# A change to a kernel

A Trainium2 kernel in raw Bass. Each change is traced through the code before it is run; then its result is given, and at the end why.

## The inputs

From the reference program:

~~~python
D_MODEL = 1024
BATCH = 1
SEQ = 256
DEPTH = 1
GRID_W = 64
NA_HEADS = 8
NA_HEAD_DIM = 64
NA_WIN_ROWS_MAX = 8
NA_WIN_COLS = 16
NA_WIDTH = NA_HEADS * NA_HEAD_DIM
MLA_HEADS = 8
MLA_Q_RANK = 256
MLA_KV_RANK = 128
MLA_NOPE_DIM = 64
MLA_ROPE_DIM = 32
MLA_V_DIM = 64
MLA_QK_DIM = MLA_NOPE_DIM + MLA_ROPE_DIM
MLA_WIDTH = MLA_HEADS * MLA_V_DIM
ROPE_THETA = 10000.0
ATTN_BLOCK = 128
IN_SPLITS = (NA_WIDTH, NA_WIDTH, NA_WIDTH, MLA_Q_RANK, MLA_KV_RANK, MLA_ROPE_DIM, D_MODEL, D_MODEL)
IN_COLS = 3 * NA_WIDTH + MLA_Q_RANK + MLA_KV_RANK + MLA_ROPE_DIM + 2 * D_MODEL
N_EXPERTS = 64
TOP_K = 8
N_GROUPS = 8
TOPK_GROUPS = 4
EXPERT_FF = 256
SHARED_FF = 256
ROUTED_SCALE = 2.5
MOE_CHUNK = 128
EPS = 1e-6
NEG_BIG = -1e30
DEPTH_2 = 2
CTX_LEN = 256
CHUNK = 128
A_HEADS = 4
A_HEAD_DIM = 128
A_W = A_HEADS * A_HEAD_DIM
B_GROUPS = 4
B_GROUP_DIM = 128
B_W = B_GROUPS * B_GROUP_DIM
AB_IN = 3 * A_W + 2 * B_W
AB_OUT = A_W + B_W
C_HEADS = 16
C_KV_HEADS = 4
C_HEAD_DIM = 64
def setup_inputs(seed=0):
    out = dict(first_inputs(seed))
    for name, value in second_inputs(seed + 1).items():
        if name != "x":
            out[name + "_2"] = value
    return out
def setup_inputs(seed=0):
    import zlib
    import numpy as np
    out = dict(_drawn_inputs(seed))
    spreads = {}
    factors = {'g_norm1': 8.0,
     'g_na_q': 8.0,
     'g_na_k': 8.0,
     'na_rpb': 8.0,
     'g_q_lat': 8.0,
     'w_uq': 3.748,
     'g_kv_lat': 8.0,
     'g_mla_q': 8.0,
     'g_mla_k': 8.0,
     'ctx_2': 4.189,
     'norm_g_2': 7.477,
     'ada_b_2': 3.0,
     'v_norm_g_2': 8.0,
     'spatial_b_2': 8.0,
     'sink_logit_2': 8.0,
     'final_g_2': 2.884}
    for name, (base, spread) in spreads.items():
        noise = np.random.default_rng([zlib.crc32(name.encode()), seed]).standard_normal(out[name].shape)
        drawn = base * np.exp(spread * noise) if base else spread * noise
        out[name] = __import__('jax').numpy.asarray(drawn.astype(out[name].dtype))
    for name, factor in factors.items():
        out[name] = (out[name] * factor).astype(out[name].dtype)
    return out
~~~

## The kernel

This version passes the check below. Parts that the changes do not touch are left out, as marked.

~~~python
from contextlib import ExitStack
import numpy as np
import concourse.bass as bass
from concourse import mybir
ALU = mybir.AluOpType
ACT = mybir.ActivationFunctionType
F32 = mybir.dt.float32
BF16 = mybir.dt.bfloat16
F32R = mybir.dt.float32r
I32 = mybir.dt.int32
U32 = mybir.dt.uint32
AXX = mybir.AxisListType.X
P = 128
# ... lines 14 to 34 left out
def units():
    pairs, quads, large, out = LARGE, LARGE + 24, 0, [("P", (E - 2, E - 1))]
    for k in KINDS_OF_UNITS[1:]:
# ... lines 38 to 40 left out
        elif k == "P":
# ... lines 42 to 77 left out
    kind = word.rstrip("0123456789")
# ... lines 79 to 103 left out
def build(nc, x_d, ctx_d, consts_d, consts2_d, vecs_d, pos_d, rpb_d, spat_d, router_d, slabs_d, exp_d, out_d):
    with ExitStack() as ctx:
# ... lines 106 to 108 left out
        def S(name):
            if name not in sems:
                sems[name] = ctx.enter_context(nc.semaphore(name))
            return sems[name]
# ... lines 113 to 125 left out
        ones = sb("ones", [P, P])
# ... lines 127 to 149 left out
        qm = ar(8192, 2048, 8, 256)
        km = ar(10240, 2048, 8, 256)
# ... lines 152 to 155 left out
        merged = qm
        sqt = ar(13312, 1024, 2, 512)
# ... lines 158 to 258 left out
        bank = [ctx.enter_context(nc.psum_tensor(f"bank{b}", [P, 512], F32)) for b in range(8)]
# ... lines 260 to 263 left out
        def full(eng, name):
            b, n = place[name]
            eng.wait_ge(psum_full[b], n + 1)
# ... lines 267 to 285 left out
        def mla_head(h):
            return dict(q=lambda t: qm[0:96, h, t * P:(t + 1) * P], k=[km[0:96, h, :]],
# ... lines 288 to 322 left out
        def _(pe):
            mmul = nc.tensor.matmul
            def open_group(name, b):
                if uses[b]:
                    pe.wait_ge(psum_done[b], uses[b])
                place[name] = (b, uses[b])
                uses[b] += 1
                return bank[b]
            def close_group(ins, name):
                ins.then_inc(psum_full[place[name][0]], 1)
# ... lines 333 to 384 left out
            def rms_sums(name, b, n_tok, tiles=KT, src=None, squared=None):
                o = open_group(name, b)
                for k in range(tiles):
                    if squared:
                        pe.wait_ge(S(squared), k + 1)
                    mm = mmul(o[:, 0:n_tok], ones[:], hT[:, k, 0:n_tok] if src is None else src(k),
                              start=(k == 0), stop=(k == tiles - 1))
                close_group(mm, name)
            def two_sums(tag, name, b, side=0):
# ... lines 394 to 396 left out
                mmul(o[:, 0:T], ones[:], hT[:, 0, lo:hi], start=True, stop=False)
                pe.wait_ge(S(tag), KT)
                close_group(mmul(o[:, 0:T], ones[:], hT[:, KT - 1, lo:hi], start=False, stop=True), name)
# ... lines 400 to 532 left out
            def head_squares(j):
                pe.wait_ge(S("sq_qk"), j + 1)
                o = open_group(("qkn", j), 6 + j % 2)
                close_group(mmul(o[:, 0:256], cc("bones"), sqt[:, j % 2, 0:256], start=True, stop=True), ("qkn", j))
# ... lines 537 to 566 left out
                leave_to_vector(i)
            for t in range(2):
                o = open_group(("qk3", t), t)
                for k in range(KT):
                    mm = mmul(o[:, 0:256], w[:, k, t * P:(t + 1) * P], hT[:, k, 0:256], start=(k == 0), stop=(k == KT - 1))
                close_group(mm, ("qk3", t))
                head_squares(2 * t)
                head_squares(2 * t + 1)
            slab_end[n] = ("qk3", 1)
            _, n = take_slab(("in", 4))
            for i in (2, 3):
                leave_to_vector(i)
            for t in range(2):
                tok_tile(("vna0", t), n, t, 2 + t)
                head_squares(4 + 2 * t)
                head_squares(5 + 2 * t)
            slab_end[n] = ("vna0", 1)
            tok_tiles("vna1", ("in", 5), 2, [1, 2])
            for i in (4, 5):
                leave_to_vector(i)
            t_tiles("ql", ("in", 6), 2, [1, 2], 256)
            for i in (6, 7):
                leave_to_vector(i)
            w, n = take_slab(("in", 7))
            w = w.rearrange("p (k c) -> p k c", k=8)
            o = open_group("kvl", 3)
            for k in range(KT):
                mm = mmul(o[:, 0:256], w[:, k, 0:P], hT[:, k, 0:256], start=(k == 0), stop=(k == KT - 1))
            close_group(mm, "kvl")
            o = open_group("krot4", 4)
            for kk in range(2):
                for g in range(4):
                    mm = mmul(o[32 * g:32 * g + 32, 0:256], w[:, 4 * kk + g, P:P + 32], hT[:, 4 * kk + g, 0:256],
                              start=(kk == 0), stop=(kk == 1))
            close_group(mm, "krot4")
            slab_end[n] = "krot4"
            leave_to_vector(8)
            pe.wait_ge(S("sq_ql"), 2)
            rms_sums("sum_ql", 5, 256, tiles=2, src=lambda k: sqt[:, k, 0:256])
            pe.wait_ge(S("sq_kvl"), 1)
            rms_sums("sum_kvl", 6, 256, tiles=1, src=lambda k: sqt[:, k, 256:512])
            done(pe, "krot4")
            o = open_group("krot", 4)
            close_group(mmul(o[64:96, 0:256], cc("fold"), lat[:, 3, :], start=True, stop=True), "krot")
            def gate_tiles(s):
                t_tiles(f"gt{s}", ("in", 8 + s), 2, [1, 2], 256)
                for f in GATE_FILL[s]:
                    ada_slab(*f)
                for i in SIDE_SUMS.get(s, ()):
                    side_sum(i)
            pe.wait_ge(S("small_set"), 4)
            gate_tiles(0)
            leave_to_vector(9)
            pe.wait_ge(S("qln"), 2)
            w, n = take_slab(("uq", 0))
            w = w[:, 0:1536].rearrange("p (k c) -> p k c", k=2)
            for g in range(4):
                o = open_group(("uq", g), 1 + g % 2)
                for h in range(2):
                    for k in range(2):
                        mm = mmul(o[0:96, 256 * h:256 * h + 256], w[:, k, 96 * (2 * g + h):96 * (2 * g + h) + 96],
                                  lat[:, k, :], start=(k == 0), stop=(k == 1))
                close_group(mm, ("uq", g))
            slab_end[n] = ("uq", 3)
            pe.wait_ge(S("kvn"), 1)
            w, n = take_slab(("ukv", 0))
            for g in range(4):
                o = open_group(("uk", g), 1 + g % 2)
                for h in range(2):
                    mm = mmul(o[0:64, 256 * h:256 * h + 256], w[:, 64 * (2 * g + h):64 * (2 * g + h) + 64],
                              lat[:, 2, :], start=True, stop=True)
                close_group(mm, ("uk", g))
            for t in range(2):
                o = open_group(("uv", t), 1 + t % 2)
                close_group(mmul(o[:, :], lat[:, 2, t * P:(t + 1) * P], w[:, 512:1024], start=True, stop=True), ("uv", t))
            slab_end[n] = ("uv", 1)
            leave_to_vector(10)
            gate_tiles(1)
            leave_to_vector(11)
            for s in (2, 3, 4):
# ... lines 647 to 666 stand in the diff
            early_attention()
            done(pe, ("na", "o", 3))
            for half in range(2):
                wa, na = take_slab(("pna", half))
                wb, nb = take_slab(("pmla", half))
                for t in range(4):
                    d = 4 * half + t
                    for tag, w, y0, b in (("pn", wa, 0, 0), ("pm", wb, 4, 1)):
                        o = open_group((tag, d), b + 2 * (d % 2))
                        if tag == "pm" and d == 0:
                            done(pe, ("mla", "o", 2))
                            done(pe, ("mla", "o", 3))
                        for k in range(4):
                            mm = mmul(o[:, 0:256], w[:, 512 * k + P * t:512 * k + P * t + P], yT[:, y0 + k, :],
                                      start=(k == 0), stop=(k == 3))
                        close_group(mm, (tag, d))
                slab_end[na] = slab_end[nb] = ("pm", d)
                if half == 0:
                    two_sums("sq3c", "sum3c", 7, side=1)
            for s in range(4):
                w, n = take_slab(("out", s))
                w = w.rearrange("p (k c) -> p k c", k=8)
                for t in range(2):
                    d = 2 * s + t
                    o = open_group(("wo", d), 4 + t)
                    for k in range(KT):
                        if d == 0:
                            pe.wait_ge(S("merged"), k + 1)
                        mm = mmul(o[:, 0:256], w[:, k, t * P:(t + 1) * P], merged[:, k, :], start=(k == 0), stop=(k == KT - 1))
                    close_group(mm, ("wo", d))
                slab_end[n] = ("wo", 2 * s + 1)
            ada_slab(*LAST_FILL[0])
            two_sums("sq2", "sum2", 0)
            for f in LAST_FILL[1:]:
                ada_slab(*f)
            pe.wait_ge(S("router_in"), 16)
            o = open_group("rtT", 4)
            for k in range(KT):
                h_tile("h2", k)
                lo = 64 * (k % 2)
                mm = mmul(o[lo:lo + 64, 0:256], wr[:, k, :], hT[:, k, 0:256], start=(k < 2), stop=(k >= KT - 2))
            close_group(mm, "rtT")
            for g in range(2):
                o = open_group(("tk", g), 1 + g)
                for k in range(4):
                    mm = nc.tensor.transpose(o[:, P * k:P * k + P], hT[:, 4 * g + k, 0:P], cc("ident"))
                close_group(mm, ("tk", g))
            done(pe, "rtT")
            o = open_group("rt", 7)
            for t in range(TT):
                mm = mmul(o[:, 64 * t:64 * t + 64], rtS[:, t * P:(t + 1) * P], cc("fold64"), start=True, stop=True)
            close_group(mm, "rt")
            for g in range(2, 4):
                o = open_group(("tk", g), 3 + g % 2)
                for k in range(4):
                    mm = nc.tensor.transpose(o[:, P * k:P * k + P],
                                             hT[:, 4 * (g % 2) + k, (g // 2) * P:(g // 2) * P + P], cc("ident"))
                close_group(mm, ("tk", g))
            t_tiles("shg", ("shg", 0), 2, [0, 7], 256)
            pe.wait_ge(S("mask"), 1)
            o = open_group("pos", 5)
            mmul(o[:, 0:64], cc("tri"), mask[:, 0, :], start=True, stop=True)
            mmul(o[:, 64:128], ones[:], mask[:, 0, :], start=True, stop=False)
            mmul(o[:, 64:128], cc("tri"), mask[:, 1, :], start=False, stop=True)
            mmul(o[:, 128:192], ones[:], mask[:, 0, :], start=True, stop=False)
            mmul(o[:, 128:192], ones[:], mask[:, 1, :], start=False, stop=True)
            mmul(o[0:64, 192:193], mask[:, 0, :], ones[:, 0:1], start=True, stop=False)
            mm = mmul(o[0:64, 192:193], mask[:, 1, :], ones[:, 0:1], start=False, stop=True)
            close_group(mm, "pos")
            _, nu = take_slab(("shu", 0))
            def shu_part(t, b, ks):
                o = open_group(("shu", t), b) if ks[0] == 0 else bk(("shu", t))
                for k in ks:
                    mm = mmul(o[:, 0:256], eight(nu)[:, k, t * P:(t + 1) * P], hT[:, k, 0:256], start=(k == 0), stop=(k == KT - 1))
                if ks[-1] == KT - 1:
                    close_group(mm, ("shu", t))
            shu_part(0, 6, range(0, 4))
            def turn_by_expert(name, src):
                o = open_group(name, 2)
                for t in range(TT):
# ... lines 747 to 845 left out
            def context_step(m, kind, i, b):
# ... lines 847 to 861 left out
                if kind == "z":
                    if i == 0:
                        pe.wait_ge(S("first_in"), 16)
                    elif i == 4:
                        held[kind] = held["ahead"]
                        arrived(held[kind])
                    elif i % 2 == 0:
# ... lines 869 to 875 left out
                elif kind == "v":
# ... lines 877 to 881 left out
                elif kind == "fa":
# ... lines 883 to 886 left out
                elif kind == "fb":
# ... lines 888 to 1130 left out
            for t in range(TT):
                mmul(open_group(("sum5", t), 2 + t)[:, 0:1], hT[:, 0, P * t:P * t + P], ones[:, 0:1], start=True, stop=False)
            to_tokens(5)
            pe.wait_ge(S("sq5"), KT)
            for t in range(TT):
                close_group(mmul(bk(("sum5", t))[:, 0:1], hT[:, KT - 1, P * t:P * t + P], ones[:, 0:1], start=False, stop=True), ("sum5", t))
# ... lines 1137 to 1204 left out
        def _(pool):
# ... lines 1206 to 1208 left out
            g.memset(ones[:], 1.0).then_inc(S("ones_set"), 1)
# ... lines 1210 to 1215 left out
            for h in range(8):
                if h == 2:
                    pool.wait_ge(S("rope_tab"), 1)
                    for gg in range(4):
                        pool.wait_ge(S("q_turned"), gg + 1)
                        for hh in range(2):
                            v = qm[0:96, 2 * gg + hh, :]
# ... lines 1223 to 1257 left out
        def _(act):
# ... lines 1259 to 1265 left out
            act.dma_start(cs[:, 0:C_EARLY], consts_d[:, 0:C_EARLY]).then_inc(S("fold_in"), 16)
            act.wait_ge(S("vec_in"), 16)
            act.wait_ge(S("silc_zero"), 2)
            a.activation(silc[:, :, 15], vv("c"), ACT.Silu)
            a.activation(silc2[:, :, 22:24], vv("c2").rearrange("p (a b) -> p a b", a=8), ACT.Silu).then_inc(S("silu_c"), 1)
            act.wait_ge(S("x_in"), 16)
            for k in range(KT):
                a.activation(hT[:, k, 0:256], xT[:, 0, k, :], ACT.Square).then_inc(S("sq1"), 1)
            def ada_quarters(batch):
                full(act, (batch, "quarters"))
                before = dict(zip(FIRST_BATCHES[1:] + [1, 2, 3], FIRST_BATCHES + [1, 2])).get(batch)
                if before:
                    full(act, (before, "columns"))
                emptied(a.copy(quarters[:], bk((batch, "quarters"))[:, 0:256]), (batch, "quarters"))
            def root(n, src, tag, cols, parts=P):
                act.wait_ge(S(tag + "_ms"), n)
                a.activation(src[0:parts, 0:cols], src[0:parts, 0:cols], ACT.Sqrt).then_inc(S(tag + "_rt"), 1)
            root(1, rstd, "n1", 256)
            def square(tag, k, side=0):
                a.activation(hT[:, k, T * side:T * side + T], xT[:, side, k, :], ACT.Square).then_inc(S(tag), 1)
            def shift(tag, k, by, side=0):
                act.wait_ge(S(tag + "_scaled"), k + 1)
                v = hT[:, k, T * side:T * side + T]
                a.activation(v, v, ACT.Identity, bias=by).then_inc(S(tag), 1)
            def load_table(f):
                a.activation(mark2[0:1, 0:1], ones[0:1, 0:1], f)
            for i in range(4):
                ada_quarters(("first", i))
                if i == 3:
                    act.dma_start(cs[:, C_EARLY:C_W], consts_d[:, C_EARLY:C_W]).then_inc(S("const_in"), 16)
                    act.dma_start(stat[0:96, 0:256].bitcast(I32), pos_d).then_inc(S("const_in"), 16)
                    act.dma_start(ve[:, V_EARLY:V_W], vecs_d[:, V_EARLY:V_W]).then_inc(S("const_in"), 16)
                for k in (2 * i, 2 * i + 1):
                    shift("h1", k, mod1[:, k:k + 1])
            for r in range(2):
                src = bass.AP(rpb_d.tensor, (5 - r) * 31 - 48, [[1, 64], [15 * 31, 8], [1, RUN]])
                act.dma_start(braw[64 * r:64 * r + 64, :, :], src).then_inc(S("bias_in"), 16)
            for s in range(4):
                for t in range(2):
                    j = 2 * s + t
                    full(act, (f"qk{s}", t))
                    if j >= 2:
                        full(act, ("qkn", j - 2))
                    a.activation(sqt[:, j % 2, 0:256], bk((f"qk{s}", t))[:, 0:256], ACT.Square).then_inc(S("sq_qk"), 1)
                    emptied(a.copy(qk[:, j, :], bk((f"qk{s}", t))[:, 0:256]), (f"qk{s}", t))
            act.wait_ge(S("angle"), 1)
            a.activation(rope_s[0:96, :], angles[0:96, 3, :], ACT.Sin)
            a.activation(rope_c[0:96, :], angles[0:96, 4, :], ACT.Sin).then_inc(S("rope_tab"), 1)
            for s in range(2):
                for t in range(2):
                    full(act, (f"vna{s}", t))
                    emptied(a.copy(vna[:, t, 256 * s:256 * s + 256], bk((f"vna{s}", t))[:, 0:256]), (f"vna{s}", t))
            for t in range(2):
                full(act, ("ql", t))
                full(act, ("qkn", 6 + t))
                a.activation(sqt[:, t, 0:256], bk(("ql", t))[:, 0:256], ACT.Square).then_inc(S("sq_ql"), 1)
                emptied(a.copy(lat[:, t, :], bk(("ql", t))[:, 0:256]), ("ql", t))
            full(act, "kvl")
            a.activation(sqt[:, 0, 256:512], bk("kvl")[:, 0:256], ACT.Square).then_inc(S("sq_kvl"), 1)
            emptied(a.copy(lat[:, 2, :], bk("kvl")[:, 0:256]), "kvl")
            full(act, "krot4")
            emptied(a.copy(lat[:, 3, :], bk("krot4")[:, 0:256]), "krot4")
            full(act, "krot")
            emptied(a.copy(lat[64:96, 3, :], bk("krot")[64:96, 0:256]), "krot")
            root(1, stat, "lt", 512)
            root(2, pr[:, :, :].rearrange("p a b -> p (a b)"), "lt", 2048)
            act.dma_start(xT[:, 1, :, :], ctx_d).then_inc(S("ctx_in"), 16)
            def gate_tiles(s):
                for t in range(2):
                    full(act, (f"gt{s}", t))
                    emptied(a.activation(sgate[:, 2 * s + t, :], bk((f"gt{s}", t))[:, 0:256], ACT.Sigmoid), (f"gt{s}", t))
            gate_tiles(0)
            for gg in range(4):
                full(act, ("uq", gg))
                emptied(a.copy(qm[0:96, 2 * gg:2 * gg + 2, :].rearrange("p a b -> p (a b)"), bk(("uq", gg))[0:96, :]), ("uq", gg))
            for gg in range(4):
                full(act, ("uk", gg))
                emptied(a.copy(km[0:64, 2 * gg:2 * gg + 2, :].rearrange("p a b -> p (a b)"), bk(("uk", gg))[0:64, :]), ("uk", gg))
            for t in range(2):
                full(act, ("uv", t))
# ... lines 1346 to 1363 stand in the diff
            for s in (5, 6, 7):
                gate_tiles(s)
            ada_quarters(1)
            def exponents(kind, i):
                nk = KINDS[kind][2]
                for h in (2 * i, 2 * i + 1):
                    act.wait_ge(S(kind + "_negmax"), h + 1)
                    if kind == "c":
                        a.activation(att[:, h % 4, 6:8], att[:, h % 4, 2:4], ACT.Exp, bias=vv("sink", h, h + 1))
                    if kind == "mla":
                        full(act, ("na", "t", h + 4, 0) if h < 4 else ("mla", "t", h - 4, 0))
                    for t in range(TT):
                        o = probs(kind, h)[:, nk * t:nk * t + nk]
                        src = bk((kind, "s", h))[:, 256 * t:256 * t + 256] if kind == "mla" else o
                        ins = a.activation(o, src, ACT.Exp, bias=att[:, h % 4, 2 + t:3 + t],
                                           scale=rq[:, 2 * h + t:2 * h + t + 1] if kind == "mla" else 1.0,
                                           accum_out=att[:, h % 4, 4 + t:5 + t])
                    if kind == "mla":
                        emptied(ins, (kind, "s", h))
                    else:
                        ins.then_inc(S(kind + "_exp"), 1)
            def turned(kind, i):
                for h in (2 * i, 2 * i + 1):
                    for j in range(KINDS[kind][2] // 256):
                        full(act, (kind, "t", h, j))
                        emptied(a.copy(turned_at(kind, h)[:, 512 * j:512 * j + 512], bk((kind, "t", h, j))[:, :]), (kind, "t", h, j))
            exponents(*EARLY[0])
            exponents(*EARLY[1])
            for p in range(8):
                turned(*EARLY[p])
                if p < 6:
                    exponents(*EARLY[p + 2])
                if p == 3:
                    ada_quarters(2)
                    act.wait_ge(S("bias_made"), 2 * 8)
                    act.dma_start(wr, router_d).then_inc(S("router_in"), 16)
            act.wait_ge(S("ctx_in"), 16)
            act.wait_ge(S("m_ready"), 4)
            for k in range(KT):
                square("sq3c", k, side=1)
            root(1, rstd[:, T:2 * T], "n3c", T)
            for k in range(KT):
                done(act, ("wo", k))
                square("sq2", k)
            root(1, rstd, "n2", 256)
            load_table(ACT.Sigmoid)
            for k in range(KT):
                shift("h2", k, mod1[:, 24 + k:25 + k])
            full(act, "rtT")
            emptied(a.copy(rtS, bk("rtT")[:, 0:256]), "rtT")
            def first_part(gg):
                full(act, ("tk", gg))
                a.copy(halves[:, 0, gg // 2, 512 * (gg % 2):512 * (gg % 2) + 512], bk(("tk", gg))[:, :]).then_inc(S("part_a"), 1)
            first_part(0)
            first_part(1)
            full(act, "rt")
            emptied(a.activation(small[:, 0:128], bk("rt")[:, 0:128], ACT.Sigmoid), "rt")
            ada_quarters(3)
            first_part(2)
            first_part(3)
            for k in range(KT):
                act.wait_ge(S("h3c_scaled"), k + 1)
                v = hT[:, k, T:2 * T]
                a.activation(v, v, ACT.Identity, bias=mod2[:, k, 1:2], scale=gs[:, k, 1:2]).then_inc(S("h3c"), 1)
            for t in range(2):
                full(act, ("shg", t))
                emptied(a.activation(shg[:, t, :], bk(("shg", t))[:, 0:256], ACT.Silu), ("shg", t))
            def gathered(j, c):
                full(act, ("xg", j, c))
                to = xg3[:, (2 * j + c // 2) % 3, 2 * (c % 2):2 * (c % 2) + 2, :]
                if 2 * j == LAST:
                    emptied(a.copy(to[:, :, 0:P], bk(("xg", j, c))[:, :].rearrange("p (a b) -> p a b", a=2)[:, :, 0:P]), ("xg", j, c))
                else:
                    emptied(a.copy(to.rearrange("p a b -> p (a b)"), bk(("xg", j, c))[:, :]), ("xg", j, c))
            def context_out(kind, i):
                name = (kind + "c", i)
                if kind == "squares":
                    for k in range(KT):
                        done(act, ("oabc", k))
                        square("sq4c", k, side=1)
                elif kind == "sum":
                    root(1, rstd[:, T:2 * T], "n4c", T)
                    load_table(ACT.Silu)
                elif kind == "norm":
                    for k in range(4 * i, 4 * i + 4):
                        shift("h4c", k, mod2[:, 24 + k, 1:2], side=1)
                elif kind == "z":
                    full(act, name)
                    emptied(a.activation(z_c(i), bk(name)[:, 0:T], ACT.Silu if i // 4 in (1, 3) else ACT.Copy), name)
                elif kind == "v":
                    full(act, name)
                    emptied(a.copy(vtok_c[i % 2][:, 256 * (i // 2):256 * (i // 2) + 256], bk(name)[:, 0:256]), name)
                elif kind == "fa":
# ... lines 1457 to 1572 left out
        def _(dve):
# ... lines 1574 to 1710 left out
            for gg in range(4):
                done(dve, ("uq", gg))
                q = qm[64:96, 2 * gg:2 * gg + 2, :].rearrange("p a b -> p (a b)")
                v.stream_shuffle(out=turned(gg), in_=q, mask=HALVES).then_inc(S("q_turned"), 1)
            done(dve, "krot")
            t2 = sqt[64:96, 0, 0:256]
# ... lines 1717 to 1720 left out
            for gg in range(4):
# ... lines 1722 to 1725 left out
                q = qm[64:96, 2 * gg:2 * gg + 2, :].rearrange("p a b -> p (a b)")
                v.tensor_tensor(q, q, turned(gg), ALU.add).then_inc(S("m_in"), 1)
            for gg in range(4):
                done(dve, ("uk", gg))
                for h in range(2):
                    last = v.tensor_copy(km[64:96, 2 * gg + h, :], lat[64:96, 3, :])
                last.then_inc(S("m_in"), 1)
# ... lines 1733 to 1736 left out
            for gg in range(4):
                full(dve, ("msum", 4 + gg))
                emptied(v.tensor_scalar(mean_of(gg), bk(("msum", 4 + gg))[0:96, :].rearrange("p (a b) -> p a b", a=2),
                                        1.0 / 96, EPS, ALU.mult, ALU.add), ("msum", 4 + gg))
            done(dve, ("msum", 7))
            done(dve, ("msum", 6))
            signal("mk_ms")
            done(dve, "mq_sums")
# ... lines 1745 to 1749 left out
            for gg in range(4):
                r = mean_of(gg)
                link(v.reciprocal(r, r))
                o = km[0:96, 2 * gg:2 * gg + 2, :]
# ... lines 1754 to 1796 left out
            for d in range(8):
                full(dve, ("pn", d))
                full(dve, ("pm", d))
                t1, t2 = sqt[:, d % 2, 0:256], sqt[:, d % 2, 256:512]
# ... lines 1801 to 1944 left out
            def context_out(kind, i):
                if kind == "fold":
                    ada(3)
                elif kind == "z" and i < 4:
# ... lines 1949 to 1952 left out
                elif kind == "sum":
                    mean("n4c", "sum4c", side=1)
                elif kind == "norm":
# ... lines 1956 to 1961 left out
                elif kind == "o":
                    context_residual(i)
                elif kind == "fb":
# ... lines 1965 to 1967 left out
                elif kind == "sp":
# ... lines 1969 to 2024 left out
            def list_more(part):
# ... lines 2026 to 2032 left out
                elif part == 1:
                    largest((0, 1))
                elif part == 2:
                    largest((2, 3))
                elif part == 3:
# ... lines 2038 to 2241 left out
    for kind, ranks_of in UNITS:
# ... lines 2243 to 2310 left out
~~~

## The check

Each version is built for the chip and then run in the instruction-level simulator with its race detector on. The run must end, and the outputs must be finite and agree with the reference within bounds. A version can fail by a data race, a semaphore race, a deadlock, NaN or inf, wrong values, a read of memory that it has not written, or a refusal by the build. The simulator fills memory that was never written with NaN and refuses most reads of bytes that still belong to an earlier tile.

## Change 1, to the kernel above

~~~diff
--- before.py
+++ after.py
@@ -647,20 +647,18 @@
                 gate_tiles(s)
             o = open_group("mq_sums", 3)
             for g in range(4):
-                pe.wait_ge(S("sq_m"), g + 1)
+                pe.wait_ge(S("sq_m"), 2 * g + 1)
                 for h in range(2):
                     for t in range(TT):
                         c = 4 * g + 2 * h + t
-                        mm = mmul(o[:, c:c + 1], sqt[0:96, g % 2, 256 * h + P * t:256 * h + P * t + P], ones[0:96, 0:1],
+                        mm = mmul(o[:, c:c + 1], sqt[0:96, 0, 256 * h + P * t:256 * h + P * t + P], ones[0:96, 0:1],
                                   start=True, stop=True)
                 if g < 3:
                     mm.then_inc(S("mq_read"), 1)
                 else:
                     close_group(mm, "mq_sums")
-            for g in range(4, 8):
-                pe.wait_ge(S("sq_m"), g + 1)
-                o = open_group(("msum", g), 1 + g % 2)
-                close_group(mmul(o[0:96, :], ones[0:96, 0:96], sqt[0:96, g % 2, :], start=True, stop=True), ("msum", g))
+                pe.wait_ge(S("sq_m"), 2 * g + 2)
+                close_group(mmul(open_group(("msum", 4 + g), 1 + g % 2)[0:96, :], ones[0:96, 0:96], sqt[0:96, 1, :], start=True, stop=True), ("msum", 4 + g))
             for s in (5, 6, 7):
                 gate_tiles(s)
             pe.wait_ge(S("qk_ready"), 8)
@@ -1346,18 +1344,17 @@
                 emptied(a.copy(vm[:, t, :], bk(("uv", t))[:, :]), ("uv", t))
             for s in (1, 2, 3):
                 gate_tiles(s)
-            for gg in range(8):
-                if gg == 2:
-                    gate_tiles(4)
-                act.wait_ge(S("m_in"), gg + 1)
-                if 2 <= gg < 5:
-                    act.wait_ge(S("mq_read"), gg - 1)
-                elif gg == 5:
-                    full(act, "mq_sums")
-                elif gg > 5:
-                    full(act, ("msum", gg - 2))
-                v = (qm if gg < 4 else km)[0:96, 2 * (gg % 4):2 * (gg % 4) + 2, :].rearrange("p a b -> p (a b)")
-                a.activation(sqt[0:96, gg % 2, :], v, ACT.Square).then_inc(S("sq_m"), 1)
+            for gg in range(4):
+                for kind, src in ((0, qm), (1, km)):
+                    if gg == 1 and kind == 0:
+                        gate_tiles(4)
+                    act.wait_ge(S("m_in"), 4 * kind + gg + 1)
+                    if gg and kind == 0:
+                        act.wait_ge(S("mq_read"), gg)
+                    elif gg:
+                        full(act, ("msum", 3 + gg))
+                    a.activation(sqt[0:96, kind, :], src[0:96, 2 * gg:2 * gg + 2, :].rearrange("p a b -> p (a b)"), ACT.Square).then_inc(S("sq_m"), 1)
+            full(act, "mq_sums")
             act.wait_ge(S("small_set"), 1)
             emptied(a.activation(rq[:, 0:16], bk("mq_sums")[:, 0:16], ACT.Sqrt, bias=last_ms[:, 2:3], scale=1.0 / 96), "mq_sums")
             root(1, pT[:, :, :].rearrange("p a b -> p (a b)"), "mk", 2048, 96)
~~~

### Trace

1. The hunks in order.
- PE, query sums: the `sq_m` threshold goes from `g + 1` to `2 * g + 1`. The operand goes from `sqt[0:96, g % 2, ...]` to `sqt[0:96, 0, ...]`. Bank 3 and `mq_read` stay.
- PE, key sums: the separate loop over 4..7 is folded into the g loop. It has threshold `2 * g + 2`, operand `sqt[0:96, 1, :]`, names `("msum", 4 + g)` and banks `1 + g % 2`.
- ACT: eight squares are reordered to q0, k0, q1, k1, q2, k2, q3, k3. Queries go to `sqt` half 0, keys to half 1. The `m_in`, `mq_read` and `msum` waits are renumbered, `gate_tiles(4)` moves to just before q1, and `full(act, "mq_sums")` moves behind the loop.

2. The `sq_m` numbering. ACT increments once per square, so q0=1, k0=2, q1=3, k1=4, q2=5, k2=6, q3=7, k3=8. PE waits for 1 then 2 at g=0, 3 then 4 at g=1, 5 then 6 at g=2, 7 then 8 at g=3. Each odd value is the query square just needed and each even one the key square. In the printed lines only ACT increments it, so no other increment can satisfy a wait early.

3. Are the sources ready? DVE raises `m_in` once per `tensor_tensor(q, q, turned(gg), ALU.add)`, giving 1..4, then once per pair of `km[64:96, ...]` copies through `last.then_inc`, giving 5..8. ACT waits for `4 * kind + gg + 1`: q0 at 1, k0 at 5, q1 at 2 (already passed), k1 at 6, q3 at 4, k3 at 8. The rows `km[0:64]` were written by ACT itself in the `uk` copies. `done(dve, ("uk", gg))` comes before the DVE increment that ACT waits for, so those rows are ordered too. `qm[0:96]` is likewise complete at the query add.

4. Is half 0 of `sqt` overwritten while PE still reads it? For q1 ACT waits `mq_read` >= 1, for q2 >= 2, for q3 >= 3. PE increments on the last of four matmuls at g=0, 1, 2. The Trainium skill's TensorE page states that matmuls start and complete in program order, so that increment covers the three before it. q0 writes after `m_in` >= 1, exactly its old wait, which also preserves its position after the DVE temporary `t2 = sqt[64:96, 0, 0:256]`, set up before the add loop. Half 0 is safe.

5. Is half 1 overwritten early? k0 waits `m_in` >= 5; the old first writer of half 1 waited only for 2. For k1, `full(act, ("msum", 3 + gg))` is `msum 4`, the matmul that read k0. For k2 it is `msum 5`, for k3 `msum 6`. Each is closed by the very matmul reading the old half, so a full bank means the read ended. That suspicion closes as well.

6. PSUM groups now overlap in time: `mq_sums` stays open in bank 3 while `msum 4..6` run. Can a start clear another group's bits? `msum 4` and `6` use bank 1, `msum 5` and `7` use bank 2. The skill's PSUM page gives the zero region as one 2 KiB bank by written quadrants, so bank 3 is untouched. Inside bank 3 every matmul is `start=True, stop=True` on its own column and nothing accumulates. The bits being cleared leaves the data in place. In the Python, the inner call does not rebind `o`; at g=1 `o[:, c:c + 1]` is still bank 3. `open_group` is evaluated before the outer `mmul`, and `place` is set before `close_group` looks it up.

7. Does the move of `gate_tiles(4)` make a cycle? PE issues `gt4` in banks 1 and 2 before `mq_sums`, needing only `gt3` emptied, which ACT does in `for s in (1, 2, 3)`. At g=0 PE passes `sq_m` 1, increments `mq_read` to 1, passes `sq_m` 2, then `open_group(("msum", 4), 1)` waits until `gt4` tile 0 is emptied. ACT after k0 runs `gate_tiles(4)`, with only `full` of `gt4` in front of it. So PE proceeds. ACT next does q1 with `m_in` 2 and `mq_read` 1, both met. At g=1 bank 2 waits for `gt4` tile 1, emptied in the same call.
The new element is that `gt4` now waits behind `m_in` >= 5. The printed DVE lines before that value wait on `uq`, `krot` and `uk`, all emptied earlier on ACT. Lines 1717 to 1725 are partly left out; no printed line ties them to `gt4`.

8. The middle and last trips. At g=2 PE reopens bank 1 for `msum 6` and needs `msum 4` emptied. DVE reaches `full(dve, ("msum", 4 + gg))` after its eight `m_in` increments, none of which waits for a square in the printed lines. It empties `msum 4` once PE has closed it at g=0. At g=3 bank 2 needs `msum 5`, emptied on DVE's second trip. ACT's k3 waits for `msum 6`, which PE produces after `sq_m` 6, that is after k2. q3 waits only for `mq_read` 3, given in g=2 before `msum 6`. No cycle shows. Lines 1733 to 1736 stand between the copies and this loop and are not printed; they give no evidence of a wait on `mq_sums`.

9. After the loops. ACT's `full(act, "mq_sums")` is satisfied at g=3, where the `else` branch closes bank 3 before `msum 7`. The Sqrt then reads 16 columns, all written: c = 4g + 2h + t covers 0..15. While ACT reads bank 3, PE may write bank 2 for `msum 7`, a different bank, so there is no collision. DVE's `done(dve, "mq_sums")` follows its `msum` loop and `signal("mk_ms")`; ACT's emptying does not depend on DVE passing it. `root(1, pT..., "mk")` waits for `mk_ms`, signalled before that point. PE's later `gate_tiles(5)` opens bank 1 after `msum 6`, which DVE empties.

10. Values and later reuse. `msum 4 + g` holds the sums of key pair g, the pair DVE reads through `mean_of(gg)`, as before. Query columns still map to head 2g + h, token tile t. Later DVE writes to `sqt` follow `full(dve, ("pn", d))`, a PE product issued after all these reads. Operands start at partition 0 with 96 rows, and a bank output of 512 fp32 is one bank: legal.

11. Weighing. The riskiest new accesses are k1..k3 rewriting half 1 of `sqt`, closed by `full(act, ("msum", 3 + gg))`, and the later emptying of `gt4`, closed by its place right after k0 with no dependence on PE's blocked `msum 4`. What remains open is an unprinted line that counts `sq_m` in the old order. The forecast is that the version passes.

Verdict before the run: it passes the check (chance of passing: 88 in 100).

### Result

The version passed the check. It also gave the right result on a Trainium2 chip.

## Why change 1 passed

A near version failed with a data race:

~~~text
PsumBankConflict: PSUM bank conflict (core 0): DVE READ(bank1) and the earlier PE WRITE(bank1) both use PSUM bank 1, partitions 0-31, and nothing orders them: the earlier instruction is PE instruction #367 and engine DVE is only synchronized with PE instructions through #363.
Prior Instruction I-583 :  PE Matmult out=[dt.float32@bank1_set+7:[[512, 128], [1, 1]]] in=[dt.float32@ones_set:[[128, 96], [1, 1]], dt.float32@arena_set+13696:[[14848, 96], [1, 128]]] start_tensor_calc=True stop_tensor_calc=True tile_size=(128, 128) tile_position=(0, 0)  update:S[mq_read]++1
[cut]
~~~

From that version to this one:

~~~diff
--- before.py
+++ after.py
@@ -659,6 +659,5 @@
                     close_group(mm, "mq_sums")
                 pe.wait_ge(S("sq_m"), 2 * g + 2)
-                o = open_group(("msum", 4 + g), 1 + g % 2)
-                close_group(mmul(o[0:96, :], ones[0:96, 0:96], sqt[0:96, 1, :], start=True, stop=True), ("msum", 4 + g))
+                close_group(mmul(open_group(("msum", 4 + g), 1 + g % 2)[0:96, :], ones[0:96, 0:96], sqt[0:96, 1, :], start=True, stop=True), ("msum", 4 + g))
             for s in (5, 6, 7):
                 gate_tiles(s)
~~~

The easiest break was the Python name `o`. `o = open_group("mq_sums", 3)` is set once, and every trip's `mmul(o[:, c:c + 1], ...)` must still mean bank 3. Folding the key sums into that loop with their own `o = open_group(...)` line kept would rebind `o`. The passing line instead passes `open_group(("msum", 4 + g), 1 + g % 2)` inline.

The near version assigned `o = open_group(("msum", 4 + g), 1 + g % 2)`. At g=1, `o` was then bank 1. The message fits exactly: column 7 is c = 4·1 + 2·1 + 1, the input offset 13696 is 13312 + 256 + 128, and the update is `mq_read`. PE #367 is four instructions after #363, which is likely the matmul closing `("msum", 4)`; the message says that DVE is synchronized with PE only through #363. The PSUM page states the rule that two engines must be kept apart by bank and quadrant.

The reordered squares also hold. Half 0 of `sqt` is rewritten only after `act.wait_ge(S("mq_read"), gg)`, and half 1 only after `full(act, ("msum", 3 + gg))`. `gate_tiles(4)` empties banks 1 and 2 before q1, so PE's `msum` 4 and 5 can open.

The trace in hindsight. Step 6 decided it: "the inner call does not rebind `o`; at g=1 `o[:, c:c + 1]` is still bank 3", which is the very line in which the near version differs. Steps 4 and 5 close the buffer reuse, and steps 7 and 8 the cycles.

Step 7 is false in saying `gt4` is issued "needing only `gt3` emptied": PE's `gate_tiles` also passes the slab `("in", 8 + s)` to `t_tiles`, whose matmuls need it, and, between gates, runs `ada_slab` and `side_sum`; all three bodies are left out.

Steps 7 and 8 rested partly on left-out DVE lines (1717 to 1720, 1722 to 1725, 1733 to 1736), and step 11 left open an unprinted count of `sq_m`. The pass settles these for the simulated build; the chip run gave the right result.

To carry over. When two loops that each open a PSUM group are merged, check on the second trip which bank the shared Python name still points to, then check that each reused buffer half waits for the matmul that read it.
